# A change to a kernel

A Trainium2 kernel in raw Bass. Each change is traced through the code before it is run; then its result is given, and at the end why.

## The inputs

From the reference program:

~~~python
D_MODEL = 2048
BATCH = 1
SEQ = 256
DEPTH = 1
SSM_GROUP = 16
SSM_WIDTH = D_MODEL // 2
SSM_GROUPS = SSM_WIDTH // SSM_GROUP
SSM_STATE = 64
DT_MIN = 0.001
DT_MAX = 0.1
N_HEADS = 16
QK_NOPE = 128
QK_ROPE = 64
V_HEAD = 128
Q_LORA = 512
KV_LORA = 512
ROPE_THETA = 10000.0
BLOCK_Q = 128
N_BRANCHES = 2
GATE_WIDTH = N_BRANCHES * D_MODEL
IN_WIDTH = SSM_WIDTH + Q_LORA + KV_LORA + QK_ROPE + GATE_WIDTH
D_FF = -(-8 * D_MODEL // (3 * 256)) * 256
DEEPNORM_ALPHA = (2.0 * DEPTH) ** 0.25
DEEPNORM_BETA = (8.0 * DEPTH) ** -0.25
LN_EPS = 1e-5
RMS_EPS = 1e-6
kernel_name = "hybrid_s5_mla_gated_deepnorm"
~~~

The reference program's inputs, by name, type and shape:

~~~text
x: float32 [1, 256, 2048]
positions: int32 [1, 256]
w_in: float32 [1, 2048, 6208]
ssm_lambda_re: float32 [1, 64, 64]
ssm_lambda_im: float32 [1, 64, 64]
ssm_log_dt: float32 [1, 64]
ssm_b_re: float32 [1, 64, 64, 16]
ssm_b_im: float32 [1, 64, 64, 16]
ssm_c_re: float32 [1, 64, 16, 64]
ssm_c_im: float32 [1, 64, 16, 64]
ssm_d: float32 [1, 64, 16]
w_glu: float32 [1, 1024, 4096]
q_norm_g: float32 [1, 512]
w_uq: float32 [1, 512, 3072]
kv_norm_g: float32 [1, 512]
w_ukv: float32 [1, 512, 4096]
w_out: float32 [1, 2048, 2048]
ln1_g: float32 [1, 2048]
ln1_b: float32 [1, 2048]
w_ffn_gate: float32 [1, 2048, 5632]
w_ffn_up: float32 [1, 2048, 5632]
w_ffn_down: float32 [1, 5632, 2048]
ln2_g: float32 [1, 2048]
ln2_b: float32 [1, 2048]
~~~

## The kernel

This version passes the check below. Parts that the changes do not touch are left out, as marked.

~~~python
from contextlib import ExitStack
import numpy as np
import concourse.bass as bass
from concourse import mybir
P = 128
TOK = 256
D = 2048
SSM_W, LORA, ROPE, HEADS = 1024, 512, 64, 16
GROUP, STATE = 16, 64
D_FF = 5632
ALPHA = 2.0 ** 0.25
LN_EPS, RMS_EPS = 1e-5, 1e-6
SM_SCALE = 1.0 / (192.0 ** 0.5)
KT = D // P
FT = D_FF // P
UT = SSM_W // P
CT = LORA // P
SLAB = 8 * P
RING = 4
HG = HEADS // 4
PAIRS = SSM_W // (2 * GROUP)
FRONT0, FRONT_PER = 0, 4
FRONT_TURNS = 9
HEAD0 = FRONT0 + FRONT_PER * FRONT_TURNS
HEAD_PER, HEAD_HOLE = 24, 5
GLU0 = HEAD0 + HEAD_PER * HG
GLU_PER = 4
OUT0 = GLU0 + GLU_PER * 8
OUT_PER = 8
FFN0 = OUT0 + OUT_PER * 4
FFN_PER, FFN_TURNS = 8, FT // 2
DOWN0 = FFN0 + FFN_PER * FFN_TURNS
DOWN_PER, DOWN_REAL = 24, 22
HEAD_REAL = HEAD_PER - 1
D_HEAD0 = HEAD0
D_GLU0 = D_HEAD0 + HEAD_REAL * HG
D_OUT0 = D_GLU0 + 32
# ... lines 38 to 40 left out
C_ID, C_MASK, C_T, C_ONES, C_INVF, C_HALFPI, C_RMSEPS, C_LNEPS = 0, 128, 384, 640, 768, 769, 770, 771
C_N = 772
# ... lines 43 to 59 left out
class Steps:
# ... lines 61 to 65 left out
    def wait(self):
        self.eng.wait_ge(self.sem, self.base + self.n)
# ... lines 68 to 73 left out
def build(nc, slabs, x, pos, consts, cols, ssm, ssm_b, ssm_c, ln_rows, out):
    with ExitStack() as ctx:
        def sem(name):
            return ctx.enter_context(nc.semaphore(name))
# ... lines 78 to 84 left out
        cst = at("cst", o, [P, C_N]); o += 3104
        col = at("col", o, [P, P_N]); o += 192
        stats = at("stats", o, [P, 2, 4, 6]); o += 192
        moments = at("moments", o, [P, 2, 2]); o += 32
        rstd = at("rstd", o, [P, 2]); o += 32
# ... lines 90 to 93 left out
        rows = at("rows", a0, [P, 2, D])
        gb = at("gb", a0 + 16384, [P, 2, D])
        a1 = a0 + 32768
        cT = at("cT", a1, [P, 2 * CT, 2, TOK], F32R)
        cosT = at("cosT", a1 + 16384, [P, 4, TOK])
        sinT = at("sinT", a1 + 20480, [P, 4, TOK])
        prod = at("prod", a1 + 24576, [P, 4, 2 * TOK])
# ... lines 101 to 112 left out
        qT = at("qT", o, [P, 4, TOK])
        kT = at("kT", o + 4096, [P, 4, TOK]); o += 18432
# ... lines 115 to 126 left out
        sp = at("ssm_small", o, [P, 12, PAIRS]); o += 1536
# ... lines 128 to 135 left out
        squares = at("squares", a1 + 24576, [P, 8, TOK])
        rinv = at("rinv", a2, [P, 2, TOK])
        ps = ctx.enter_context(nc.psum_tensor("ps", [P, 8, 512], F32))
        GEMM, BU, YP, SC, PT, OP = 0, 2, 4, 5, 6, 7
# ... lines 140 to 142 left out
        hi_ready, lo_ready, slab_used = sem("hi_ready"), sem("lo_ready"), sem("slab_used")
        half_done, gemm_free = sem("half_done"), sem("gemm_free")
        in_x = [sem("in_x_left"), sem("in_x_right")]
        in_cst, in_small, in_rows, in_gb = sem("in_cst"), sem("in_small"), sem("in_rows"), sem("in_gb")
# ... lines 147 to 152 left out
        sq_ready, ss_psum, rms_root, c_ready, c_hi, c_lo = (sem(n) for n in (
            "sq_ready", "ss_psum", "rms_root", "c_ready", "c_hi", "c_lo"))
        slots_ready, phase_ready, trig_ready, bu_psum, rotated, states_ready, c_done = (
# ... lines 156 to 164 left out
        glu_tanh, mix_sum, mix_hi, mix_lo = (sem(n) for n in (
# ... lines 166 to 168 left out
        ffn_silu, ffn_prod, act_hi, act_lo, out_ready = (sem(n) for n in (
# ... lines 170 to 172 left out
        def _(sy):
            def load(v, at_dram, s):
                sy.wait_ge(lo_ready, v - (RING - 1))
                sy.dma_start(raw[:, s:s + 1, :], slabs[bass.ds(at_dram, 1)].rearrange("a p n -> p a n")
                             ).then_inc(raw_ready[s], 16)
            def skip(v, s):
                sy.wait_ge(lo_ready, v - (RING - 1))
                sy.sem_inc(raw_ready[s], 16)
            sy.dma_start(xrow[:, :, 0:D // 2], x.rearrange("(t p) d -> p t d", p=P)[:, :, 0:D // 2]).then_inc(in_x[0], 16)
            sy.dma_start(cst[:], consts).then_inc(in_cst, 16)
            sy.dma_start(raw[:, 0:1, :], slabs[0:1].rearrange("a p n -> p a n")).then_inc(raw_ready[0], 16)
            sy.dma_start(xrow[:, :, D // 2:], x.rearrange("(t p) d -> p t d", p=P)[:, :, D // 2:]).then_inc(in_x[1], 16)
# ... lines 185 to 187 left out
            sy.dma_start(col[:], cols).then_inc(in_small, 16)
            sy.dma_start(sp[:, 0:3, :], ssm).then_inc(in_small, 16)
            sy.dma_start(bpar[:], ssm_b).then_inc(in_small, 16)
            sy.dma_start(cP[:], ssm_c).then_inc(in_small, 16)
            sy.dma_start(posi[:], pos.to_broadcast([P, TOK])).then_inc(in_small, 16)
            with sy.Fori(1, FRONT_TURNS) as i:
                for k in range(FRONT_PER):
                    load(i * FRONT_PER + k, i * FRONT_PER + k, k)
            with sy.Fori(0, HG) as i:
                for k in range(HEAD_PER):
                    v = i * HEAD_PER + HEAD0 + k
                    if k == HEAD_HOLE:
# ... lines 200 to 212 stand in the diff
                for k in range(FFN_PER):
                    load(i * FFN_PER + FFN0 + k, i * FFN_PER + D_FFN0 + k, k % RING)
            sy.wait_ge(h_rows, 4)
            sy.dma_start(gb[:], ln_rows[1:2].rearrange("a b n -> a (b n)").to_broadcast([P, 2 * D])
                         .rearrange("p (b n) -> p b n", b=2)).then_inc(in_gb, 16)
            with sy.Fori(0, 4) as i:
                for k in range(DOWN_PER):
                    v = i * DOWN_PER + DOWN0 + k
# ... lines 221 to 225 left out
            for k in range(4):
                sy.wait_ge(out_ready, k + 1)
                t, h = k // 2, k % 2
                sy.dma_start(out_v[:, t, h * 1024:(h + 1) * 1024],
                             rows[:, t, h * 1024:(h + 1) * 1024]).then_inc(out_stored, 16)
            sy.wait_ge(out_stored, 64)
        def low_part(eng, unit, v, s, empty_after=0):
            eng.wait_ge(hi_ready, v + 1)
            unit.tensor_tensor(wlo[:, s, :], raw[:, s, :], whi[:, s, :].bitcast(F32), ALU.subtract
                               ).then_inc(lo_ready, 1 + empty_after)
        @block.gpsimd
        def _(po):
            nc.gpsimd.memset(bpad[:], 0.0).then_inc(b_padded, 1)
            nc.gpsimd.memset(cslot[:], 0.0).then_inc(b_padded, 1)
            with po.Fori(0, FRONT_TURNS) as i:
                for k in range(FRONT_PER):
                    low_part(po, nc.gpsimd, i * FRONT_PER + FRONT0 + k, k)
            with po.Fori(0, HG) as i:
                for k in range(HEAD_PER):
                    if k != HEAD_HOLE:
                        low_part(po, nc.gpsimd, i * HEAD_PER + HEAD0 + k, k % RING, int(k + 1 == HEAD_HOLE))
# ... lines 247 to 253 stand in the diff
                po.wait_ge(h_rows, 2 * t + 1)
                nc.gpsimd.tensor_tensor(rows[:, t, :], rows[:, t, :], gb[:, 1, :], ALU.add).then_inc(h_rows, 1)
        @block.scalar
        def _(ac):
            st = Steps(ac, act_step)
            def high(i, start, per, k, hole=()):
                if k % per in hole:
                    return
                s = (start + k) % RING
                v = i * per + (start + k)
                if isinstance(i, int) and i == 0 and start + k < RING:
                    ac.wait_ge(raw_ready[s], 16)
                else:
                    ac.wait_ge(raw_ready[s], i * (16 * per // RING) + 16 * ((start + k) // RING + 1))
                    ac.wait_ge(slab_used, v - (RING - 1))
                empty = 0
                while (k + 1 + empty) % per in hole:
                    empty += 1
                nc.scalar.activation(whi[:, s, :], raw[:, s, :], ACT.Copy).then_inc(hi_ready, 1 + empty)
            for k in range(8):
                ac.wait_ge(xt_psum, k + 1)
                nc.scalar.activation(xT[:, 2 * k:2 * k + 2, 0, :],
                                     ps[:, 2 + k % 6, :].rearrange("p (a t) -> p a t", a=2), ACT.Copy).then_inc(xt_hi, 1)
                if k < RING:
                    high(0, 0, FRONT_PER, k)
# ... lines 279 to 315 stand in the diff
            with ac.Fori(0, HG) as i:
                def hp(k):
                    high(i, HEAD0, HEAD_PER, k, (HEAD_HOLE,))
                ac.wait_ge(y_free, i * 2 + 1)
                nc.scalar.activation(bslot[:], bT[:, bass.ds(i * 2, 2)], ACT.Copy).then_inc(slots_ready, 1)
                for g in range(2):
                    nc.scalar.activation(cslot[g * 64:(g + 1) * 64, :, :, g * GROUP:(g + 1) * GROUP],
                                         cP[g * 64:(g + 1) * 64, bass.ds(i * 8, 8)], ACT.Copy).then_inc(slots_ready, 1)
                nc.scalar.activation(uslot[:], zT[:, bass.ds(i * 2 + 10, 2), :], ACT.Copy).then_inc(slots_ready, 1)
                def trig(n):
                    ac.wait_ge(phase_ready, i * 2 + n + 1)
                    nc.scalar.activation(sinT[:], cosT[:], ACT.Sin, scale=TWO_PI).then_inc(trig_ready, 1)
                    ac.wait_ge(trig_ready, i * 6 + 3 * n + 1)
                    nc.scalar.activation(cosT[:], cosT[:], ACT.Abs).then_inc(trig_ready, 1)
                    ac.wait_ge(trig_ready, i * 6 + 3 * n + 2)
                    nc.scalar.activation(cosT[:], cosT[:], ACT.Sin, scale=-TWO_PI,
                                         bias=cst[:, C_HALFPI:C_HALFPI + 1]).then_inc(trig_ready, 1)
                def exps(h):
                    ac.wait_ge(max_ready, i * 4 + h + 1)
                    nc.scalar.activation(prob[:, 0:P], prob[:, 0:P], ACT.Exp, bias=sm[:, 2:3], scale=SM_SCALE,
                                         accum_out=sm[:, 4:5]).then_inc(exp_done, 1)
                    nc.scalar.activation(prob[:, P:384], prob[:, P:384], ACT.Exp, bias=sm[:, 3:4], scale=SM_SCALE,
                                         accum_out=sm[:, 5:6]).then_inc(exp_done, 1)
                def tanh_gate(g):
                    ac.wait_ge(gemm_free, i * 20 + 18 + 12 + g + 1)
                    to = mla[:, bass.ds(i * 4 + g, 1), :] if g < 4 else gate[:, bass.ds(i * 4 + g - 4, 1), :]
                    nc.scalar.activation(to, gsum[:, g % 2:g % 2 + 1, :], ACT.Tanh, scale=0.5).then_inc(gate_done, 1)
                def copy_pt(h):
                    ac.wait_ge(pt_psum, i * 4 + h + 1)
                    nc.scalar.activation(probT[:], ps[:, PT, 0:384], ACT.Copy).then_inc(pt_copied, 1)
                hp(4)
                trig(0)
# ... lines 348 to 357 stand in the diff
                        copy_pt(g)
            for m in range(UT):
                ac.wait_ge(y_free, m + 2)
                nc.scalar.activation(zT[:, 10 + m, :], zT[:, 10 + m, :], ACT.Gelu_apprx_tanh).then_inc(y_act, 1)
            for m in range(UT):
                ac.wait_ge(y_act, m + 1)
                nc.scalar.activation(yT[:, m, 0, :], zT[:, 10 + m, :], ACT.Copy).then_inc(y_hi, 1)
            with ac.Fori(0, 8) as i:
                for e in range(2):
                    high(i, GLU0, GLU_PER, 2 * e + RING)
                    high(i, GLU0, GLU_PER, 2 * e + 1 + RING)
                    ac.wait_ge(gemm_free, i * 4 + 98 + 2 * e + 2)
                    nc.scalar.activation(tmpB[:, 1, :], tmpB[:, 1, :], ACT.Tanh, scale=0.5).then_inc(glu_tanh, 1)
                    ac.wait_ge(mix_sum, i * 2 + e + 1)
                    nc.scalar.activation(mixT[:, bass.ds(i * 2 + e, 1), 0, :], tmpB[:, 4:5, :], ACT.Copy,
                                         scale=0.5).then_inc(mix_hi, 1)
# ... lines 374 to 376 left out
            ac.wait_ge(var_ready, 1)
            nc.scalar.activation(rstd[:], moments[:, :, 1], ACT.Sqrt, bias=cst[:, C_LNEPS:C_LNEPS + 1]).then_inc(root_ready, 1)
            for k in range(KT):
                ac.wait_ge(h_f32, k + 1)
                nc.scalar.activation(hT[:, k, 0, :], tmp[:, k % 4, :], ACT.Copy).then_inc(h_hi, 1)
            with ac.Fori(0, FFN_TURNS) as i:
                for e in range(2):
                    high(i, FFN0, FFN_PER, 4 * e + RING)
                    high(i, FFN0, FFN_PER, 4 * e + 1 + RING)
                    ac.wait_ge(gemm_free, i * 4 + 138 + 2 * e + 1)
# ... lines 387 to 389 left out
                    ac.wait_ge(ffn_prod, i * 2 + e + 1)
                    nc.scalar.activation(act[:, bass.ds(i * 2 + e, 1), 0, :], tmp[:, 3:4, :], ACT.Copy).then_inc(act_hi, 1)
# ... lines 392 to 397 left out
            ac.wait_ge(var_ready, 2)
            nc.scalar.activation(rstd[:], moments[:, :, 1], ACT.Sqrt, bias=cst[:, C_LNEPS:C_LNEPS + 1]).then_inc(root_ready, 1)
        @block.tensor
        def _(pe):
            mm = nc.tensor.matmul
# ... lines 403 to 435 left out
            def front_turn(i, first):
                for e in range(2):
                    bank_free(i * 2 + e)
                    for h in range(2):
                        v = i * 4 + 2 * e + h
                        weights_in(v)
                        if first and e == 0:
                            pe.wait_ge(xt_lo, 4 * h + 4)
# ... lines 444 to 456 stand in the diff
                for q in range(2):
                    for n in range(4):
                        ins = nc.tensor.transpose(ps[:, 2 + q, n * P:(n + 1) * P],
                                                  bpad[:, c, (4 * q + n) * P:(4 * q + n + 1) * P], ident)
# ... lines 461 to 467 stand in the diff
                def latent_tiles(k, m, n_tiles, src0, extra=0):
                    weights_in(v0 + k)
                    for b in range(n_tiles):
                        bank_free(m0 + m + b)
                        ins = feature_tile((m + b) % 2, k % RING, CT * b, cT, range(src0, src0 + CT), True, True, None)
                        if b < n_tiles - 1:
                            ins.then_inc(half_done, 1)
                    ins.then_inc(slab_used, 1 + extra)
                def b_product(b):
                    if b == 0:
                        pe.wait_ge(slots_ready, i * 4 + 4)
                    pe.wait_ge(rotated, i * 4 + b + 1)
                    for e in range(2):
                        q = 2 * (b % 2) + e
                        for c in range(2):
                            ins = mm(ps[:, BU + e, c * TOK:(c + 1) * TOK], bslot[32 * q:32 * q + 32, b // 2, c, :],
                                     uslot[32 * q:32 * q + 32, b // 2, :], start=True, stop=True)
                    ins.then_inc(bu_psum, 1)
                def c_product(b):
                    pe.wait_ge(states_ready, i * 4 + b + 1)
# ... lines 488 to 494 left out
                    ins.then_inc(c_done, 1)
                def score(h):
# ... lines 497 to 501 left out
                    for q, (c0, n) in enumerate(((0, P), (P, 2 * P))):
                        o_ = ps[:, SC, c0:c0 + n]
# ... lines 504 to 507 left out
                def turn_probs(h):
# ... lines 509 to 511 left out
                    nc.tensor.transpose(ps[:, PT, 2 * P:3 * P], prob[:, 2 * P:3 * P], ident).then_inc(pt_psum, 1)
# ... lines 513 to 520 left out
                def gate_tile(g):
                    bank_free(m0 + 12 + g)
                    for h in range(2):
                        k = 8 + 2 * g + h
                        weights_in(v0 + k)
                        ins = feature_tile(g % 2, k % RING, 0, xT, range(8 * h, 8 * h + 8), h == 0, h == 1, None)
                        ins.then_inc(slab_used, 1)
# ... lines 528 to 534 left out
                for h in range(2):
# ... lines 536 to 542 left out
                    ins.then_inc(slab_used, 1)
# ... lines 544 to 549 left out
                gate_tile(1)
                values(0)
                turn_probs(1)
                score(2)
                gate_tile(2)
# ... lines 555 to 571 stand in the diff
                for e in range(4):
                    bank_free(i * 4 + (98 + e))
                    weights_in(i * GLU_PER + (GLU0 + e))
                    for kt in range(UT):
                        if isinstance(i, int) and e == 0:
                            pe.wait_ge(y_lo, kt + 1)
                        ins = feature_tile(e % 2, e, kt, yT, (kt,), kt == 0, kt == UT - 1, None)
                    ins.then_inc(slab_used, 1)
# ... lines 580 to 588 stand in the diff
                            bank_free(i * 2 + 130 + t)
                        ins = row_tile(t, k % RING, t, mixT, (2 * k, 2 * k + 1), k == 0, k == OUT_PER - 1)
# ... lines 591 to 596 stand in the diff
                    if k >= 6 and t == 0:
                        pe.wait_ge(h_f32, 2 * (k - 6) + 2)
                    for a in range(2):
                        ins = nc.tensor.transpose(ps[:, 2 + k % 6, a * TOK + t * P:a * TOK + (t + 1) * P],
                                                  rows[:, t, (2 * k + a) * P:(2 * k + a + 1) * P], ident)
                ins.then_inc(h_psum, 1)
            def ffn_turn(i, first):
                for e in range(4):
                    bank_free(i * 4 + 138 + e)
                    for h in range(2):
# ... lines 607 to 613 left out
                        ins.then_inc(slab_used, 1)
# ... lines 615 to 618 left out
            with pe.Fori(0, 4) as i:
                for k in range(DOWN_REAL):
# ... lines 621 to 627 left out
                    ins.then_inc(slab_used, 1 + (DOWN_PER - DOWN_REAL) * (k == DOWN_REAL - 1))
        @block.vector
        def _(ve):
            st = Steps(ve, dve_step)
            V = nc.vector
            def tile_sum(out_, bank, slab=None, half=None):
                if slab is not None:
                    ve.wait_ge(slab_used, slab + 1)
                else:
                    ve.wait_ge(half_done, half + 1)
                V.tensor_reduce(out_, ps[:, bank, :].rearrange("p (a t) -> p t a", a=2), mybir.AxisListType.X, ALU.add
                                ).then_inc(gemm_free, 1)
# ... lines 640 to 648 left out
            st(V.tensor_tensor(w[0], im, dt, ALU.mult)); st.wait()
            st(V.tensor_scalar(w[0], w[0], INV_2PI, None, ALU.mult)); st.wait()
            st(V.tensor_scalar(w[1], w[0], MAGIC, None, ALU.add)); st.wait()
            st(V.tensor_scalar(w[1], w[1], MAGIC, None, ALU.subtract)); st.wait()
            V.tensor_tensor(theta, w[0], w[1], ALU.subtract).then_inc(ssm_phase, 1)
            st(V.tensor_tensor(w[2], re, re, ALU.mult))
            st(V.tensor_tensor(w[3], im, im, ALU.mult)); st.wait()
            st(V.tensor_tensor(w[2], w[2], w[3], ALU.add)); st.wait()
# ... lines 657 to 659 left out
            st(V.tensor_tensor(sn, mag, sn, ALU.mult)); st.wait()
            st(V.tensor_scalar(cs, cs, -1.0, None, ALU.add)); st.wait()
            st(V.tensor_tensor(w[0], cs, re, ALU.mult))
            st(V.tensor_tensor(w[1], sn, im, ALU.mult)); st.wait()
            st(V.tensor_tensor(w[0], w[0], w[1], ALU.add))
            st(V.tensor_tensor(w[4], sn, re, ALU.mult))
            st(V.tensor_tensor(w[3], cs, im, ALU.mult)); st.wait()
            st(V.tensor_tensor(w[1], w[4], w[3], ALU.subtract))
            st(V.tensor_tensor(w[0], w[0], w[2], ALU.mult)); st.wait()
            st(V.tensor_tensor(w[1], w[1], w[2], ALU.mult)); st.wait()
# ... lines 670 to 675 left out
            st(V.tensor_tensor(pr[3], bpar[:, 0], wide(w[1]), ALU.mult)); st.wait()
            ve.wait_ge(b_padded, 2)
            for g in range(2):
                half = slice(64 * g, 64 * g + 64)
                for c, (one, two, op) in enumerate(((0, 1, ALU.subtract), (2, 3, ALU.add))):
                    V.tensor_tensor(bpad[half, c].rearrange("p (a b) -> p a b", a=PAIRS)[:, :, g * GROUP:(g + 1) * GROUP],
                                    pr[one][half], pr[two][half], op).then_inc(b_padded, 1)
            st(V.tensor_scalar(cP[:, :, 1, :], cP[:, :, 1, :], -1.0, None, ALU.mult))
            st(V.tensor_copy(ang[:, 0, :], posi[:])); st.wait()
            st(V.tensor_scalar(ang[:, 0, :], ang[:, 0, :], cst[:, C_INVF:C_INVF + 1], None, ALU.mult)); st.wait()
            st(V.tensor_scalar(ang[:, 1, :], ang[:, 0, :], INV_2PI, MAGIC, ALU.mult, ALU.add)); st.wait()
            st(V.tensor_scalar(ang[:, 1, :], ang[:, 1, :], MAGIC, None, ALU.subtract)); st.wait()
# ... lines 688 to 694 stand in the diff
            def rotate(t1, t2, out1, out2, signal, before=None):
                a, b, c, d = (prod[:, n, 0:TOK] for n in range(4))
                st(V.tensor_tensor(a, t1, cosr, ALU.mult))
                st(V.tensor_tensor(b, t2, sinr, ALU.mult))
                st(V.tensor_tensor(c, t1, sinr, ALU.mult))
                st(V.tensor_tensor(d, t2, cosr, ALU.mult)); st.wait()
                st(V.tensor_tensor(out1, a, b, ALU.subtract))
                ins = V.tensor_tensor(out2, c, d, ALU.add)
# ... lines 703 to 709 left out
            for n in range(2):
                ve.wait_ge(rms_root, n + 1)
                st(V.reciprocal(rinv[:, n, :], rinv[:, n, :])); st.wait()
                for m in range(CT * n, CT * n + CT):
                    V.scalar_tensor_tensor(zT[:, m, :], zT[:, m, :], col[:, P_CG + m:P_CG + m + 1], rinv[:, n, :],
                                           ALU.mult, ALU.mult).then_inc(c_ready, 1)
            for m in range(8):
                ve.wait_ge(c_hi, m + 1)
# ... lines 718 to 724 stand in the diff
                V.memset(start[:, n:n + 1], 0.0).then_inc(s_, 1)
            with ve.Fori(0, HG) as i:
                st.enter(i, DVE_HEAD_STEPS)
                v0, m0 = i * HEAD_PER + HEAD0, i * 20 + 18
                xR, xI = scan[:, 0], scan[:, 1]
                sR, sI = states[:, 0], states[:, 1]
                def phases(n):
                    for e in range(4):
                        th = sp[:, 4, bass.ds(i * 8 + (4 * n + e), 1)]
                        st(V.tensor_scalar(sinT[:, e, :], tvals, th, MAGIC, ALU.mult, ALU.add))
                    st.wait()
                    st(V.tensor_scalar(sinT[:], sinT[:], MAGIC, None, ALU.subtract)); st.wait()
                    for e in range(4):
# ... lines 738 to 780 stand in the diff
                                                 uslot[:, n, :], col[:, bass.ds(i * 2 + (P_D + n), 1)],
                                                 ps[:, YP, 0:TOK], ALU.mult, ALU.add)
                    ins.then_inc(y_free, 1)
                def softmax_max(h):
                    ve.wait_ge(scores, i * 4 + h + 1)
                    V.memset(start[:, 4:5], 0.0)
                    st(V.tensor_tensor_reduce(prob[:, 0:P], ps[:, SC, 0:P], cst[:, C_MASK + P:C_MASK + 2 * P], 1.0,
                                              NEG, ALU.add, ALU.max, sm[:, 0:1]))
                    st(V.tensor_tensor_reduce(prob[:, P:384], ps[:, SC, P:384], cst[:, C_MASK:C_MASK + 2 * P], 1.0,
                                              NEG, ALU.add, ALU.max, sm[:, 1:2])); st.wait()
                    V.tensor_scalar(sm[:, 2:4], sm[:, 0:2], -SM_SCALE, None, ALU.mult).then_inc(max_ready, 1)
                def normalise(h):
                    ve.wait_ge(exp_done, i * 8 + 2 * h + 2)
                    st(V.reciprocal(sm[:, 4:6], sm[:, 4:6])); st.wait()
                    st(V.tensor_scalar(prob[:, 0:P], prob[:, 0:P], sm[:, 4:5], None, ALU.mult))
                    V.tensor_scalar(prob[:, P:384], prob[:, P:384], sm[:, 5:6], None, ALU.mult).then_inc(prob_ready, 1)
                def gate_sum(g):
                    if g >= 2:
                        ve.wait_ge(gate_done, i * 8 + g - 1)
                    tile_sum(gsum[:, g % 2, :], g % 2, v0 + 9 + 2 * g)
                def head_out(h):
                    ve.wait_ge(o_psum, i * 4 + h + 1)
# ... lines 803 to 814 stand in the diff
                ve.wait_ge(gemm_free, m0 + 10)
                rotate(prod[:, 0, TOK:], prod[:, 1, TOK:], qr[:, 0, :], qr[:, 1, :], qk_ready)
                ve.wait_ge(half_done, i * 6 + 6)
                V.tensor_copy(vT[:, 0, :], ps[:, 0, :]).then_inc(gemm_free, 1)
# ... lines 819 to 851 stand in the diff
            for m in range(UT):
                ve.wait_ge(y_hi, m + 1)
                V.tensor_tensor(yT[:, m, 1, :], zT[:, 10 + m, :], yT[:, m, 0, :].bitcast(F32), ALU.subtract).then_inc(y_lo, 1)
            with ve.Fori(0, 8) as i:
                st.enter(i, DVE_GLU_STEPS)
                for e in range(2):
# ... lines 858 to 862 left out
                    st(V.scalar_tensor_tensor(tmpB[:, 2, :], tmpB[:, 1, :], 1.0, tmpB[:, 0, :], ALU.add, ALU.mult)); st.wait()
                    st(V.scalar_tensor_tensor(tmpB[:, 3:4, :], gate[:, bass.ds(kt, 1), :], 1.0, tmpB[:, 2:3, :],
                                              ALU.add, ALU.mult)); st.wait()
# ... lines 866 to 871 left out
                    ins.then_inc(mix_lo, 1)
                    ve.wait_ge(mix_lo, kt + 1)
            st.leave(8, DVE_GLU_STEPS)
            def residual_panel(i, m, half0, v_last):
                for t in range(2):
                    if t == 0:
                        ve.wait_ge(half_done, i + half0 + 1)
                    else:
                        ve.wait_ge(slab_used, v_last + 1)
                    r_ = rows[:, t, bass.ds(i * 512, 512)]
                    ins = V.scalar_tensor_tensor(r_, r_, ALPHA, ps[:, t, :], ALU.mult, ALU.add)
                    ins.then_inc(gemm_free, 1)
                    ve.wait_ge(gemm_free, m + t + 1)
                    st(V.bn_stats(stats[:, t, bass.ds(i, 1), :].rearrange("p a b -> p (a b)"), r_))
            def statistics():
                st.wait()
# ... lines 888 to 902 stand in the diff
            st(V.reciprocal(rstd[:], rstd[:])); st.wait()
            for t in range(2):
                V.tensor_scalar(rows[:, t, :], rows[:, t, :], moments[:, t, 0:1], rstd[:, t:t + 1], ALU.subtract,
                                ALU.mult).then_inc(normed, 1)
            def h_low(k):
                ve.wait_ge(h_hi, k + 1)
                V.tensor_tensor(hT[:, k, 1, :], tmp[:, k % 4, :], hT[:, k, 0, :].bitcast(F32), ALU.subtract).then_inc(h_lo, 1)
# ... lines 910 to 921 left out
            with ve.Fori(0, FFN_TURNS) as i:
                for e in range(2):
# ... lines 924 to 937 left out
                    ins = V.tensor_tensor(act[:, bass.ds(n, 1), 1, :], tmp[:, 3:4, :],
                                          act[:, bass.ds(n, 1), 0, :].bitcast(F32), ALU.subtract)
                    ins.then_inc(act_lo, 1)
                    ve.wait_ge(act_lo, n + 1)
            ve.wait_ge(h_rows, 4)
# ... lines 943 to 951 stand in the diff
                down_turn(i, False)
            st.leave(3, DVE_DOWN_STEPS)
            down_turn(3, True)
# ... lines 955 to 967 stand in the diff
    if k >= SLAB:
        return t.reshape(m // P, P, k // SLAB, SLAB).transpose(0, 2, 1, 3).reshape(-1, P, SLAB)
    n = SLAB // k
    return t.reshape(m // P // n, n, P, k).transpose(0, 2, 1, 3).reshape(-1, P, SLAB)
def blocks_for_rows(w):
    return w.reshape(-1, 2, P, 512).transpose(0, 2, 1, 3).reshape(-1, P, SLAB)
def pack_slabs(w_in, w_uq, w_ukv, w_glu, w_out, w_gate, w_up, w_down):
# ... lines 975 to 978 left out
    half = ROPE // 2
# ... lines 980 to 1047 left out
~~~

## The check

Each version is built for the chip and then run in the instruction-level simulator with its race detector on. The run must end, and the outputs must be finite and agree with the reference within bounds. A version can fail by a data race, a semaphore race, a deadlock, NaN or inf, wrong values, a read of memory that it has not written, or a refusal by the build. The simulator fills memory that was never written with NaN and refuses most reads of bytes that still belong to an earlier tile.

## Change 1, to the kernel above

~~~diff
--- before.py
+++ after.py
@@ -200,13 +200,20 @@
                         skip(v, k % RING)
                     else:
                         load(v, i * HEAD_REAL + D_HEAD0 + k - (k > HEAD_HOLE), k % RING)
-            sy.wait_ge(slab_used, GLU0)
-            sy.dma_start(rows[:], x.rearrange("(t p) d -> p t d", p=P)).then_inc(in_rows, 16)
-            sy.dma_start(gb[:], ln_rows[0:1].rearrange("a b n -> a (b n)").to_broadcast([P, 2 * D])
-                         .rearrange("p (b n) -> p b n", b=2)).then_inc(in_gb, 16)
-            with sy.Fori(0, (FFN0 - GLU0) // 4) as i:
+            with sy.Fori(0, 4) as i:
                 for k in range(4):
                     load(i * 4 + GLU0 + k, i * 4 + D_GLU0 + k, k)
+                sy.wait_ge(slab_used, GLU0)
+                sy.dma_start(rows[:, :, bass.ds(i * 512, 512)],
+                             x.rearrange("(t p) d -> p t d", p=P)[:, :, bass.ds(i * 512, 512)]).then_inc(in_rows, 16)
+            with sy.Fori(0, 4) as i:
+                for k in range(4):
+                    load(i * 4 + (GLU0 + 16) + k, i * 4 + (D_GLU0 + 16) + k, k)
+                sy.dma_start(gb[:, :, bass.ds(i * 512, 512)],
+                             ln_rows[0:1, :, bass.ds(i * 512, 512)].to_broadcast([P, 2, 512])).then_inc(in_gb, 16)
+            with sy.Fori(0, 8) as i:
+                for k in range(4):
+                    load(i * 4 + OUT0 + k, i * 4 + D_OUT0 + k, k)
             for k in range(FFN_PER):
                 load(FFN0 + k, D_FFN0 + k, k % RING)
             with sy.Fori(1, FFN_TURNS) as i:
@@ -247,7 +254,7 @@
             with po.Fori(0, 8) as i:
                 for k in range(GLU_PER):
                     low_part(po, nc.gpsimd, i * GLU_PER + GLU0 + k, k)
-            po.wait_ge(in_gb, 16)
+            po.wait_ge(in_gb, 64)
             for t in range(2):
                 po.wait_ge(h_psum, 8)
                 nc.gpsimd.tensor_tensor(rows[:, t, :], rows[:, t, :], gb[:, 0, :], ALU.mult).then_inc(h_rows, 1)
@@ -279,37 +286,39 @@
             ac.wait_ge(in_small, 80)
             ac.wait_ge(in_cst, 16)
             nc.scalar.activation(sp[:, 2, :], sp[:, 2, :], ACT.Exp).then_inc(ssm_exp, 1)
+            high(0, FRONT0, FRONT_PER, RING)
             ac.wait_ge(ssm_phase, 1)
             nc.scalar.activation(sp[:, 3, :], sp[:, 3, :], ACT.Exp).then_inc(ssm_exp, 1)
+            high(0, FRONT0, FRONT_PER, RING + 1)
             ac.wait_ge(ssm_phase, 2)
             nc.scalar.activation(sp[:, 5, :], sp[:, 4, :], ACT.Sin, scale=TWO_PI).then_inc(ssm_trig, 1)
             st(nc.scalar.activation(sp[:, 6, :], sp[:, 4, :], ACT.Abs))
             st.wait()
             nc.scalar.activation(sp[:, 6, :], sp[:, 6, :], ACT.Sin, scale=-TWO_PI,
                                  bias=cst[:, C_HALFPI:C_HALFPI + 1]).then_inc(ssm_trig, 1)
+            high(0, FRONT0, FRONT_PER, RING + 2)
+            high(0, FRONT0, FRONT_PER, RING + 3)
             ac.wait_ge(rope_phase, 1)
             nc.scalar.activation(ropecs[:, 1, :], ang[:, 0, :], ACT.Sin).then_inc(rope_trig, 1)
             st(nc.scalar.activation(ropecs[:, 0, :], ang[:, 0, :], ACT.Abs))
             st.wait()
             nc.scalar.activation(ropecs[:, 0, :], ropecs[:, 0, :], ACT.Sin, scale=-1.0,
                                  bias=cst[:, C_HALFPI:C_HALFPI + 1]).then_inc(rope_trig, 1)
-            with ac.Fori(0, 5) as i:
+            with ac.Fori(1, 5) as i:
                 for k in range(FRONT_PER):
                     high(i, FRONT0, FRONT_PER, k + RING)
             for m in range(8):
                 ac.wait_ge(gemm_free, m + 1)
                 nc.scalar.activation(squares[:, m, :], zT[:, m, :], ACT.Square).then_inc(sq_ready, 1)
-            high(5, FRONT0, FRONT_PER, RING)
-            high(5, FRONT0, FRONT_PER, RING + 1)
+            for k in range(FRONT_PER):
+                high(5, FRONT0, FRONT_PER, k + RING)
             for n in range(2):
                 ac.wait_ge(ss_psum, n + 1)
-                nc.scalar.activation(rinv[:, n, :], ps[:, SC, n * TOK:(n + 1) * TOK], ACT.Sqrt, scale=1.0 / LORA,
+                nc.scalar.activation(rinv[:, n, :], ps[:, SC + n, 0:TOK], ACT.Sqrt, scale=1.0 / LORA,
                                      bias=cst[:, C_RMSEPS:C_RMSEPS + 1]).then_inc(rms_root, 1)
             for m in range(8):
                 ac.wait_ge(c_ready, m + 1)
                 nc.scalar.activation(cT[:, m, 0, :], zT[:, m, :], ACT.Copy).then_inc(c_hi, 1)
-            high(5, FRONT0, FRONT_PER, RING + 2)
-            high(5, FRONT0, FRONT_PER, RING + 3)
             with ac.Fori(6, FRONT_TURNS) as i:
                 for k in range(FRONT_PER):
                     high(i, FRONT0, FRONT_PER, k + RING)
@@ -348,10 +357,10 @@
                 for k in range(6, 12):
                     hp(k)
                 for g in range(8):
+                    if g < 4:
+                        exps(g)
                     if g == 3:
                         trig(1)
-                    if g < 4:
-                        exps(g)
                     hp(12 + 2 * g), hp(13 + 2 * g)
                     tanh_gate(g)
                     if g < 4:
@@ -444,13 +453,13 @@
                         ins = feature_tile(e, 2 * e + h, 0, xT, range(8 * h, 8 * h + 8), h == 0, h == 1, None)
                         ins.then_inc(slab_used, 1)
             front_turn(0, True)
-            with pe.Fori(1, 5) as i:
+            with pe.Fori(1, 6) as i:
                 front_turn(i, False)
             for n in range(2):
                 for m in range(CT):
                     pe.wait_ge(sq_ready, CT * n + m + 1)
-                    ins = mm(ps[:, SC, n * TOK:(n + 1) * TOK], cst[:, C_ONES:C_ONES + P], squares[:, CT * n + m, :],
-                             start=(m == 0), stop=(m == CT - 1), skip_group_check=True)
+                    ins = mm(ps[:, SC + n, 0:TOK], cst[:, C_ONES:C_ONES + P], squares[:, CT * n + m, :],
+                             start=(m == 0), stop=(m == CT - 1))
                 ins.then_inc(ss_psum, 1)
             pe.wait_ge(b_padded, 6)
             for c in range(2):
@@ -461,7 +470,7 @@
                     ins.then_inc(bt_psum, 1)
                 if c == 0:
                     pe.wait_ge(bt_copied, 2)
-            with pe.Fori(5, FRONT_TURNS) as i:
+            with pe.Fori(6, FRONT_TURNS) as i:
                 front_turn(i, False)
             with pe.Fori(0, HG) as i:
                 v0, m0 = i * HEAD_PER + HEAD0, i * 20 + 18
@@ -555,17 +564,17 @@
                 values(1)
                 turn_probs(2)
                 score(3)
+                gate_tile(3)
                 c_product(1)
-                b_product(2)
-                gate_tile(3)
                 values(2)
                 turn_probs(3)
+                b_product(2)
                 gate_tile(4)
                 values(3)
                 b_product(3)
                 gate_tile(5)
+                gate_tile(6)
                 c_product(2)
-                gate_tile(6)
                 gate_tile(7)
                 c_product(3)
             def glu_turn(i):
@@ -580,9 +589,10 @@
             glu_turn(0)
             with pe.Fori(1, 8) as i:
                 glu_turn(i)
-            pe.wait_ge(mix_lo, KT)
-            with pe.Fori(0, 4) as i:
+            def out_turn(i, first):
                 for k in range(OUT_PER):
+                    if first:
+                        pe.wait_ge(mix_lo, 2 * k + 2)
                     weights_in(i * OUT_PER + OUT0 + k)
                     for t in range(2):
                         if k == 0:
@@ -591,6 +601,9 @@
                         if k == OUT_PER - 1 and t == 0:
                             ins.then_inc(half_done, 1)
                     ins.then_inc(slab_used, 1)
+            out_turn(0, True)
+            with pe.Fori(1, 4) as i:
+                out_turn(i, False)
             for k in range(8):
                 for t in range(2):
                     pe.wait_ge(normed, t + 1)
@@ -688,7 +701,7 @@
             for part in (PI_A, PI_B, PI_C):
                 st(V.scalar_tensor_tensor(ang[:, 0, :], ang[:, 1, :], -part, ang[:, 0, :], ALU.mult, ALU.add)); st.wait()
             V.tensor_scalar(ang[:, 0, :], ang[:, 0, :], 3.1415925, -3.1415925, ALU.min, ALU.max).then_inc(rope_phase, 1)
-            with ve.Fori(0, 5) as i:
+            with ve.Fori(0, 6) as i:
                 for e in range(2):
                     tile_sum(zT[:, bass.ds(i * 2 + e, 1), :].rearrange("p a t -> p (a t)"), e, i * 4 + 2 * e + 1)
             cosr, sinr = ropecs[:, 0, :], ropecs[:, 1, :]
@@ -718,7 +731,7 @@
                 V.tensor_tensor(cT[:, m, 1, :], zT[:, m, :], cT[:, m, 0, :].bitcast(F32), ALU.subtract).then_inc(c_lo, 1)
             ve.wait_ge(rope_trig, 2)
             rotate(zT[:, 8, :], zT[:, 9, :], zT[:, 8, :], zT[:, 9, :], None)
-            with ve.Fori(5, FRONT_TURNS) as i:
+            with ve.Fori(6, FRONT_TURNS) as i:
                 for e in range(2):
                     tile_sum(zT[:, bass.ds(i * 2 + e, 1), :].rearrange("p a t -> p (a t)"), e, i * 4 + 2 * e + 1)
             for n, s_ in enumerate((c_done, rotated, o_read, y_free)):
@@ -738,43 +751,47 @@
                         th = sp[:, 4, bass.ds(i * 8 + (4 * n + e), 1)]
                         ins = V.scalar_tensor_tensor(cosT[:, e, :], tvals, th, sinT[:, e, :], ALU.mult, ALU.subtract)
                     ins.then_inc(phase_ready, 1)
-                def to_scan(b):
-                    if b % 2 == 0:
-                        ve.wait_ge(trig_ready, i * 6 + 3 * (b // 2) + 3)
+                def trig_of(b):
+                    return cosT[:, 2 * (b % 2):2 * (b % 2) + 2, :], sinT[:, 2 * (b % 2):2 * (b % 2) + 2, :]
+                def of_pairs(a):
+                    return a.rearrange("p (a t) -> p a t", a=2)
+                def turn_back(b, half):
+                    c_, s_ = trig_of(b)
+                    uR, uI = ps[:, BU:BU + 2, 0:TOK], ps[:, BU:BU + 2, TOK:512]
+                    if half == 0:
+                        if b % 2 == 0:
+                            ve.wait_ge(trig_ready, i * 6 + 3 * (b // 2) + 3)
+                        else:
+                            ve.wait_ge(states_ready, i * 4 + b)
+                        ve.wait_ge(bu_psum, i * 4 + b + 1)
+                        st(V.tensor_tensor(of_pairs(prod[:, 0]), uR, c_, ALU.mult))
+                        st(V.tensor_tensor(of_pairs(prod[:, 1]), uI, s_, ALU.mult))
                     else:
-                        ve.wait_ge(states_ready, i * 4 + b)
-                    ve.wait_ge(bu_psum, i * 4 + b + 1)
-                    o_ = 2 * (b % 2)
-                    c_, s_ = cosT[:, o_:o_ + 2, :], sinT[:, o_:o_ + 2, :]
-                    uR, uI = ps[:, BU:BU + 2, 0:TOK], ps[:, BU:BU + 2, TOK:512]
-                    pr_ = [prod[:, n, :] for n in range(4)]
-                    wide_ = [p_.rearrange("p (a t) -> p a t", a=2) for p_ in pr_]
-                    st(V.tensor_tensor(wide_[0], uR, c_, ALU.mult))
-                    st(V.tensor_tensor(wide_[1], uI, s_, ALU.mult))
-                    st(V.tensor_tensor(wide_[2], uI, c_, ALU.mult))
-                    V.tensor_tensor(wide_[3], uR, s_, ALU.mult).then_inc(rotated, 1)
+                        st(V.tensor_tensor(of_pairs(prod[:, 2]), uI, c_, ALU.mult))
+                        V.tensor_tensor(of_pairs(prod[:, 3]), uR, s_, ALU.mult).then_inc(rotated, 1)
+                def combine(b):
                     ve.wait_ge(rotated, i * 4 + b + 2)
-                    st(V.tensor_tensor(pr_[0], pr_[0], pr_[1], ALU.add))
-                    st(V.tensor_tensor(pr_[2], pr_[2], pr_[3], ALU.subtract)); st.wait()
-                    for e in range(2):
-                        a_ = sp[:, 3, bass.ds(i * 8 + (2 * b + e), 1)].to_broadcast([P, TOK])
-                        cut = slice(e * TOK, (e + 1) * TOK)
-                        st(V.tensor_tensor_scan(xR[:, cut], a_, pr_[0][:, cut], 0.0, ALU.mult, ALU.add))
-                        st(V.tensor_tensor_scan(xI[:, cut], a_, pr_[2][:, cut], 0.0, ALU.mult, ALU.add))
-                def to_states(b):
-                    o_ = 2 * (b % 2)
-                    c_ = cosT[:, o_:o_ + 2, :].rearrange("p a t -> p (a t)")
-                    s_ = sinT[:, o_:o_ + 2, :].rearrange("p a t -> p (a t)")
-                    pr_ = [prod[:, n, :] for n in range(4)]
-                    st.wait()
-                    st(V.tensor_tensor(pr_[0], xR, c_, ALU.mult))
-                    st(V.tensor_tensor(pr_[1], xI, s_, ALU.mult))
-                    st(V.tensor_tensor(pr_[2], xI, c_, ALU.mult))
-                    st(V.tensor_tensor(pr_[3], xR, s_, ALU.mult)); st.wait()
-                    ve.wait_ge(c_done, i * 4 + b + 1)
-                    st(V.tensor_tensor(sR, pr_[0], pr_[1], ALU.subtract))
-                    ins = V.tensor_tensor(sI, pr_[2], pr_[3], ALU.add)
-                    ins.then_inc(states_ready, 1)
+                    st(V.tensor_tensor(prod[:, 0], prod[:, 0], prod[:, 1], ALU.add))
+                    st(V.tensor_tensor(prod[:, 2], prod[:, 2], prod[:, 3], ALU.subtract))
+                def recur(b, e):
+                    if e == 0:
+                        st.wait()
+                    a_ = sp[:, 3, bass.ds(i * 8 + (2 * b + e), 1)].to_broadcast([P, TOK])
+                    cut = slice(e * TOK, (e + 1) * TOK)
+                    st(V.tensor_tensor_scan(xR[:, cut], a_, prod[:, 0, cut], 0.0, ALU.mult, ALU.add))
+                    st(V.tensor_tensor_scan(xI[:, cut], a_, prod[:, 2, cut], 0.0, ALU.mult, ALU.add))
+                def turn_forward(b, half):
+                    c_, s_ = trig_of(b)
+                    if half == 0:
+                        st.wait()
+                        st(V.tensor_tensor(of_pairs(prod[:, 0]), of_pairs(xR), c_, ALU.mult))
+                        st(V.tensor_tensor(of_pairs(prod[:, 1]), of_pairs(xI), s_, ALU.mult))
+                        st(V.tensor_tensor(of_pairs(prod[:, 2]), of_pairs(xI), c_, ALU.mult))
+                    else:
+                        st(V.tensor_tensor(of_pairs(prod[:, 3]), of_pairs(xR), s_, ALU.mult)); st.wait()
+                        ve.wait_ge(c_done, i * 4 + b + 1)
+                        st(V.tensor_tensor(sR, prod[:, 0], prod[:, 1], ALU.subtract))
+                        V.tensor_tensor(sI, prod[:, 2], prod[:, 3], ALU.add).then_inc(states_ready, 1)
                 def y_tile(n):
                     ve.wait_ge(c_done, i * 4 + 2 * n + 3)
                     ins = V.scalar_tensor_tensor(zT[:, bass.ds(i * 2 + (10 + n), 1), :].rearrange("p a t -> p (a t)"),
@@ -803,12 +820,19 @@
                     ve.wait_ge(gate_done, i * 8 + h + 1)
                     g_ = mla[:, bass.ds(i * 4 + h, 1), :].rearrange("p a t -> p (a t)")
                     V.scalar_tensor_tensor(g_, g_, 1.0, ps[:, OP, 0:TOK], ALU.add, ALU.mult).then_inc(o_read, 1)
+                def latent_pair(k, to, h):
+                    tile_sum(to[:, h, :], 0, half=i * 6 + k + h // 2)
+                    tile_sum(to[:, h + 1, :], 1, slab=v0 + k + h // 2)
                 phases(0)
-                for k, to in ((0, qT), (2, kT)):
-                    for h in range(0, 4, 2):
-                        tile_sum(to[:, h, :], 0, half=i * 6 + k + h // 2)
-                        tile_sum(to[:, h + 1, :], 1, slab=v0 + k + h // 2)
-                to_scan(0)
+                latent_pair(0, qT, 0)
+                latent_pair(0, qT, 2)
+                latent_pair(2, kT, 0)
+                turn_back(0, 0)
+                latent_pair(2, kT, 2)
+                turn_back(0, 1)
+                combine(0)
+                recur(0, 0)
+                recur(0, 1)
                 st.wait()
                 tile_sum(prod[:, 0, TOK:], 0, half=i * 6 + 4)
                 tile_sum(prod[:, 1, TOK:], 1, slab=v0 + 4)
@@ -819,33 +843,49 @@
                 ve.wait_ge(slab_used, v0 + 8)
                 V.tensor_copy(vT[:, 1, :], ps[:, 1, :]).then_inc(gemm_free, 1)
                 softmax_max(0)
-                to_states(0)
+                turn_forward(0, 0)
                 normalise(0)
-                to_scan(1)
+                turn_forward(0, 1)
                 gate_sum(0)
                 softmax_max(1)
-                to_states(1)
+                turn_back(1, 0)
+                turn_back(1, 1)
                 normalise(1)
+                combine(1)
                 gate_sum(1)
+                recur(1, 0)
                 head_out(0)
                 softmax_max(2)
-                phases(1)
+                recur(1, 1)
                 normalise(2)
+                turn_forward(1, 0)
                 gate_sum(2)
+                turn_forward(1, 1)
                 head_out(1)
                 softmax_max(3)
+                phases(1)
+                normalise(3)
+                gate_sum(3)
                 y_tile(0)
-                normalise(3)
-                to_scan(2)
-                gate_sum(3)
                 head_out(2)
-                to_states(2)
+                turn_back(2, 0)
+                turn_back(2, 1)
+                combine(2)
                 gate_sum(4)
+                recur(2, 0)
+                recur(2, 1)
                 head_out(3)
-                to_scan(3)
+                turn_forward(2, 0)
                 gate_sum(5)
-                to_states(3)
+                turn_forward(2, 1)
+                turn_back(3, 0)
+                turn_back(3, 1)
                 gate_sum(6)
+                combine(3)
+                recur(3, 0)
+                recur(3, 1)
+                turn_forward(3, 0)
+                turn_forward(3, 1)
                 gate_sum(7)
                 y_tile(1)
             st.leave(HG, DVE_HEAD_STEPS)
@@ -888,15 +928,16 @@
                 for t in range(2):
                     ins = V.bn_aggr(moments[:, t, :], stats[:, t, :, :].rearrange("p a b -> p (a b)"))
                 ins.then_inc(var_ready, 1)
-            ve.wait_ge(in_rows, 16)
+            ve.wait_ge(in_rows, 64)
             ve.wait_ge(lo_ready, OUT0)
             for k in range(RING):
                 low_part(ve, V, OUT0 + k, k)
             with ve.Fori(0, 4) as i:
                 st.enter(i, DVE_OUT_STEPS)
-                for k in range(OUT_PER):
+                for k in range(OUT_PER - 1):
                     low_part(ve, V, i * OUT_PER + OUT0 + RING + k, k % RING)
                 residual_panel(i, i * 2 + 130, 6 * HG, i * OUT_PER + OUT0 + OUT_PER - 1)
+                low_part(ve, V, i * OUT_PER + OUT0 + RING + OUT_PER - 1, RING - 1)
             st.leave(4, DVE_OUT_STEPS)
             statistics()
             ve.wait_ge(root_ready, 1)
@@ -943,9 +984,12 @@
             def down_turn(i, last):
                 for k in range(DOWN_REAL - RING):
                     low_part(ve, V, i * DOWN_PER + DOWN0 + RING + k, k % RING, 2 * (k == DOWN_REAL - RING - 1))
+                if not last:
+                    for k in range(2):
+                        low_part(ve, V, i * DOWN_PER + DOWN0 + DOWN_PER + k, k)
                 residual_panel(i, i * 2 + (138 + 2 * FT), 6 * HG + 4, i * DOWN_PER + DOWN0 + DOWN_REAL - 1)
                 if not last:
-                    for k in range(RING):
+                    for k in range(2, RING):
                         low_part(ve, V, i * DOWN_PER + DOWN0 + DOWN_PER + k, k)
             with ve.Fori(0, 3) as i:
                 st.enter(i, DVE_DOWN_STEPS)
@@ -955,13 +999,12 @@
             statistics()
             ve.wait_ge(root_ready, 2)
             st(V.reciprocal(rstd[:], rstd[:])); st.wait()
-            ve.wait_ge(in_gb, 32)
+            ve.wait_ge(in_gb, 80)
             for t in range(2):
                 for h in range(2):
                     r_, cut = rows[:, t, h * 1024:(h + 1) * 1024], slice(h * 1024, (h + 1) * 1024)
-                    st(V.tensor_scalar(r_, r_, moments[:, t, 0:1], rstd[:, t:t + 1], ALU.subtract, ALU.mult)); st.wait()
-                    st(V.tensor_tensor(r_, r_, gb[:, 0, cut], ALU.mult)); st.wait()
-                    V.tensor_tensor(r_, r_, gb[:, 1, cut], ALU.add).then_inc(out_ready, 1)
+                    st(V.scalar_tensor_tensor(r_, r_, moments[:, t, 0:1], gb[:, 0, cut], ALU.subtract, ALU.mult)); st.wait()
+                    V.scalar_tensor_tensor(r_, r_, rstd[:, t:t + 1], gb[:, 1, cut], ALU.mult, ALU.add).then_inc(out_ready, 1)
 def blocks_for_features(w):
     k, m = w.shape
     t = w.reshape(k // P, P, m // P, P).transpose(2, 1, 0, 3).reshape(m // P, P, k)
~~~

### Trace

1. Hunks in order.
- Sync: `rows` and first `gb` loads become four 512-column DMAs each; `in_rows`, `in_gb` reach 64.
- Pool: `in_gb` wait 64.
- ACT front: `high` v=4..7 interleaved with the SSM activations; v=24..27 all before the Sqrt; Sqrt reads `ps[:, SC+n, 0:TOK]`.
- ACT head: `exps(3)` before `trig(1)`.
- PE: front turn 5 before the square sums; sums go to banks 4+1=5 (SC) and 6 (PT); head order changed; `out_turn` waits `mix_lo` per k.
- DVE: front sums 0..5 first; scan helpers split and reordered; `in_rows` 64; `low_part` calls moved around `residual_panel`; `in_gb` 80; final norm in two instructions.

2. DMA counts. `in_rows`: 4×16=64, waited at 64. `in_gb`: 64, plus 16 for the second load, gives 80. The second load follows `sy.wait_ge(h_rows, 4)`, which follows Pool's wait for 64, so 64 means exactly the four pieces. Only full totals are waited on, so sharing one semaphore is sound. `rows` pieces follow `wait_ge(slab_used, GLU0)`; the `gb` pieces come later on the same sequencer. Slab indices: GLU0=36+96=132, OUT0=164; loops cover 132..147, 148..163, 164..195; FFN0=196. D_OUT0=D_GLU0+32 matches. Cycle? `slab_used`≥132 depends on no load after 135. The destinations are disjoint column cuts; the source `ln_rows[0:1,:,ds]` broadcast gives [P,2,512], equal to the destination.

3. Is `gb` or `rows` memory still in use in the GLU phase? The old loads were issued at `slab_used`≥132 too; the new ones are issued at that point or later, so no earlier overwrite appears. Aliases at `a0` are in lines left out.

4. ACT front, v=4..7. `high(0,0,4,4)`: s=0, waits `raw_ready[0]`≥32 and `slab_used`≥1. `slab_used` 1 needs `xt_lo`≥4 and slab 0's low part. v=5 needs 2 (`xt_lo` 8). v=6,7 need `slab_used` 3,4: e=1, `bank_free(1)`, the first use of bank 1. The `xt_lo` producer is in left-out lines 640 to 648, ahead of the DVE SSM chain, so it precedes `ssm_phase`. v=7 comes after the `ssm_trig` increments, so DVE's chain proceeds to `rope_phase` unblocked.

5. Front turn 5. PE runs slabs 20..23 before the sums. ACT's `Fori(1,5)` makes v=8..23; v=23 needs `slab_used` 20. PE `bank_free(10), (11)` need DVE sums 8, 9; DVE now runs 12 sums before waiting `rms_root`. ACT squares need `gemm_free` 1..8; v=24..27 need `slab_used` 21..24, supplied by turn 5 without the Sqrt. Loads 24..27 need `lo_ready` 21..24 from Pool. PE then sums, ACT roots, DVE continues. Sum 10, 11 write `zT[:,10:12]`, untouched by the normalisation of 0..7. No cycle.

6. Banks 5 and 6 for the sums. Each group opens with `start=(m==0)` in its own bank, 256 fp32 columns. Earlier users: x transposes in banks 2+k%6, read by ACT and the low-part producer; PE waited `xt_lo` 8 in turn 0 (4h+4, h=1). ACT reads bank 5 while PE writes bank 6: different banks. Next writers: bank 5 `score(0)`, bank 6 `turn_probs(0)`. These follow latent tiles reading `cT`, which descends from `rms_root` 2 through `c_ready`; `turn_probs` also follows `exps` on ACT, behind the Sqrt. The `bpad` transposes use banks 2, 3 only.

7. Step count on DVE. Old per b: 3+2+4 in `to_scan`, 4+1 in `to_states` =14. New: 2+1+2+2+2+3+(1+1)=14. `DVE_HEAD_STEPS` still holds.

8. DVE same-engine hazards on `prod`. `combine` waits `rotated`≥i*4+b+2 (one initial increment), on the last of the four products; the PSUM page of the Trainium skill calls the DVE queue strict FIFO, and the same single wait stood before. `recur(b,0)` starts with `st.wait()`, covering both combine writes; `recur(b,1)` is behind that wait. `turn_forward(b,0)` waits for the scans before overwriting `prod[0..2]`; half 1 writes `prod[3]`, last read by `combine`, already waited. `turn_back(1,0)` waits `states_ready` for `turn_forward(0,1)`.

9. `turn_back(2,0)` waits only `trig_ready` i*6+6. Does it cover `turn_forward(1,1)`'s reads of `prod`? Trig follows `phase_ready`, raised in `phases(1)`, which now follows `turn_forward(1,1)` on DVE, with `st.wait()`s between. The `sI` instruction is not a step, but it precedes waited steps, exactly the chain that the old order `to_states(1)`…`phases(1)` had. `phases(1)` writes `sinT` after `turn_forward(1,1)`'s `st.wait()` has covered its `s_` and `c_` reads. Closed by that wait.

10. `rotate` writes `prod[:, n, 0:TOK]` and reads `prod[0/1, TOK:]`. It comes after `recur(0,1); st.wait()`. `turn_forward(0,0)` then overwrites `prod[0..2]`; `rotate`'s `out2` reads c, d, and `softmax_max(0)` lies between with a `scores` wait and `st.wait()`, unchanged in relative order. `turn_back(0,0)` at i+1 follows `phases(0)` and trig as in step 9.

11. Head deadlock, start. DVE `turn_back(0,0)` needs `bu_psum` 1 after three latent pairs (`gemm_free` m0+6). If PE issues `b_product(0)` after k=3, tiles m=6,7 need only m0+5, m0+6; after k=4 it would need m0+7, a cycle. Its place is in lines 528 to 534, left out. The old DVE ran `to_scan(0)` before the k=4 sums but after all four pairs, so the old order does not exclude this.

12. Middle. PE gate(1), score(2): DVE reaches `gate_sum(1)` after `turn_back(1)`, needing `b_product(1)`, in left-out lines; old DVE ran `to_scan(1)` before `gate_sum(0)`, so it precedes gate(1) or earlier. gate(2) needs `gate_sum(0)`; `turn_probs(2)` needs `normalise(2)`; gate(3) needs `gate_sum(1)`; `c_product(1)` needs `turn_forward(1,1)`, after `gate_sum(2)`, whose `gate_done` 1 comes from `tanh_gate(0)`. `turn_probs(3)` needs `normalise(3)`: `exps(3)` follows `softmax_max(3)` (score(3) issued before `c_product(1)`). ACT then `trig(1)`, `phases(1)` precedes `normalise(3)`. hp(18), hp(19) need `slab_used` v0+15, v0+16: gate(3) done. `gate_sum(3)` needs `gate_done` 2. `y_tile(0)` needs `c_done` i*4+3: `c_product(1)`. `b_product(2)` waits `rotated`, then feeds `turn_back(2)`.

13. End. gate(4) weights v0+16,17 came at g=2. `values(3)` needs `copy_pt(3)`, after `tanh_gate(3)`. `b_product(3)` needs `turn_back(2,1)`. gate(5) needs `gate_sum(3)`, gate(6) `gate_sum(4)`; `c_product(2)` needs `turn_forward(2,1)` after `gate_sum(5)`, which needs `gate_done` 4. Bank YP: `c_product(2)` follows `y_tile(0)` through `states_ready`. gate(7) needs `gate_sum(5)`; `turn_forward(3,1)` needs `c_product(2)`; `gate_sum(7)` needs `tanh_gate(5)`, behind hp(23) at `slab_used` v0+20. All resolve.

14. Out phase. `mix_lo` 2k+2 covers tiles 2k, 2k+1. Turn i: lows up to v0+10 need `slab_used` v0+7, obtainable since lows ≤v0+6 exist; the panel needs v0+8, with low v0+7 done. Low v0+11, slot 3, follows. `lo_ready` order stays ascending.

15. Down phase. v0+24, v0+25 before the panel: `high` needs `slab_used` v0+21 (slabs to v0+20) and v0+22; the last real slab v0+21 adds 3, giving v0+24. Its low was made in the first loop. Slots 0, 1 were used by v0+20, v0+21, ordered through `hi_ready`. No dependence on the panel.

16. Final norm: ((r−mean)·g)·rstd+b equals the old value up to rounding; scalars are fp32 [P,1], with a wait between.

17. No printed line shows a fault. The open point is `b_product(0)`'s position (step 11), a possible deadlock resting on unseen lines. The riskiest visible access is `turn_back(2,0)` rewriting `prod`, closed by `ve.wait_ge(trig_ready, ...)` through `phases(1)`. The forecast is a pass.

Verdict before the run: it passes the check (chance of passing: 66 in 100).

### Result

The version passed the check.

## Why change 1 passed

A near version failed with a data race:

~~~text
PsumBankConflict: PSUM bank conflict (core 0): Activation READ(ps) and the earlier PE WRITE(ps) both use PSUM bank 5, partitions 0-31, and nothing orders them: the earlier instruction is PE instruction #424 and engine Activation is only synchronized with PE instructions through #420.
Prior Instruction I-2196 :  PE Matmult wait:S[sq_ready]>=8 out=[dt.float32@ps_set+2816:[[4096, 128], [1, 256]]] in=[dt.float32@squares_97_set+1792:[[2048, 128], [1, 256]], dt.float32@cst_52_set+640:[[772, 128], [1, 128]]] start_tensor_calc=False stop_tensor_calc=True tile_size=(128, 128) tile_position=(0, 0)  update:S[ss_psum]++1
[cut]
~~~

From that version to this one:

~~~diff
--- before.py
+++ after.py
@@ -315,5 +315,5 @@
             for n in range(2):
                 ac.wait_ge(ss_psum, n + 1)
-                nc.scalar.activation(rinv[:, n, :], ps[:, SC, n * TOK:(n + 1) * TOK], ACT.Sqrt, scale=1.0 / LORA,
+                nc.scalar.activation(rinv[:, n, :], ps[:, SC + n, 0:TOK], ACT.Sqrt, scale=1.0 / LORA,
                                      bias=cst[:, C_RMSEPS:C_RMSEPS + 1]).then_inc(rms_root, 1)
             for m in range(8):
@@ -459,6 +459,6 @@
                 for m in range(CT):
                     pe.wait_ge(sq_ready, CT * n + m + 1)
-                    ins = mm(ps[:, SC, n * TOK:(n + 1) * TOK], cst[:, C_ONES:C_ONES + P], squares[:, CT * n + m, :],
-                             start=(m == 0), stop=(m == CT - 1), skip_group_check=True)
+                    ins = mm(ps[:, SC + n, 0:TOK], cst[:, C_ONES:C_ONES + P], squares[:, CT * n + m, :],
+                             start=(m == 0), stop=(m == CT - 1))
                 ins.then_inc(ss_psum, 1)
             pe.wait_ge(b_padded, 6)
~~~

Moving front turn 5 ahead of the square sums, `pe.Fori(1, 6)`, removes an ordering that the base kernel relied on. There both sums shared bank `SC` (5), but ACT ran `high(5, FRONT0, FRONT_PER, RING)` before the Sqrt. That call waits `slab_used` 21, which PE raised only in turn 5, after both sum groups. After the move, `slab_used` 21 to 24 arrive before the sums. The first Sqrt is then ordered only by `ac.wait_ge(ss_psum, n + 1)`, which covers group 0 alone.

The near version kept `ps[:, SC, n * TOK:(n + 1) * TOK]`. I-2196 is the last matmul of group 1: `sq_ready>=8`, offset 2816 = 5×512+256. ACT was synchronized through #420, four matmuls (`CT`) before #424. The reader is likely the n=0 Sqrt; the message is cut before naming it.

The rule comes from the Trainium skill, "PSUM — Partial Sum Buffer", and the message agrees with it: two engines on one bank and quadrant collide even at disjoint columns, so guarding goes by bank. With `ps[:, SC + n, 0:TOK]` on both sides, group 1 is in bank 6 while ACT reads bank 5, and the Sqrt on bank 6 waits `ss_psum` 2. The passing version on a chip: not run.

The trace in hindsight. Step 6 decided it: "ACT reads bank 5 while PE writes bank 6". It missed that moving turn 5 removed the `slab_used` 21 cover, and step 17 ranked the `prod` rewrite as riskier than the bank split.

Step 8 is false for b=0: "`prod[3]`, last read by `combine`". `rotate` runs later, and its `out2` reads `d`, which is `prod[:, 3, 0:TOK]`.

Step 9 is false in "waits only `trig_ready`": `turn_back(2,0)` also runs `ve.wait_ge(bu_psum, i * 4 + b + 1)`. PE issues `b_product(2)` behind `c_product(1)`, which waits `states_ready` i*4+2, so that wait covers `turn_forward(1,1)` as well.

Step 4 guessed where the `xt_lo` producer stands. Steps 5, 6, 11, 12 and 13 rested on left-out lines: `bank_free`, the wait for `cT`, the places of `b_product(0)` and `b_product(1)`. The pass settles the doubt of step 11: no deadlock in the simulator.

To carry over. When PE work is moved ahead of matmul groups that share a PSUM bank, check whether the reader on another engine was ordered behind all groups only by an unrelated wait such as `slab_used`. If it now waits per group, and PE does not wait for the reader before the next group, each group needs its own bank or quadrant, because disjoint columns do not separate them.
